# A change to a kernel

A Trainium2 kernel in raw Bass for eight cores. Each change is traced through the code before it is run; then its result is given, and at the end why.

## The inputs

From the reference program:

~~~python
D_MODEL = 2048
BATCH = 2
SEQ = 4096
DEPTH = 1
MIX_WIDTH = D_MODEL
A_WIDTH = MIX_WIDTH // 2
B_WIDTH = MIX_WIDTH - A_WIDTH
CHUNK = 128
A_HEAD_DIM = 128
A_HEADS = A_WIDTH // A_HEAD_DIM
POOL_WINDOWS = (2, 4, 8, 16)
B_GROUPS = len(POOL_WINDOWS)
B_GROUP_DIM = B_WIDTH // B_GROUPS
IN_WIDTH = 2 * A_WIDTH + B_WIDTH
D_FF = 4 * D_MODEL
EPS = 1e-6
kernel_name = "hybrid_sgu_pool_block"
def setup_inputs(seed: int = 0) -> dict:
    key = jax.random.key(seed)
    ks = jax.random.split(key, 16)
    f32 = jnp.float32
    x = jax.random.normal(ks[0], (BATCH, SEQ, D_MODEL), f32)
    g_mix = 1.0 + 0.05 * jax.random.normal(ks[1], (DEPTH, D_MODEL), f32)
    w_in = jax.random.normal(ks[2], (DEPTH, D_MODEL, IN_WIDTH), f32) * D_MODEL ** -0.5
    g_v = 1.0 + 0.05 * jax.random.normal(ks[3], (DEPTH, A_WIDTH), f32)
    w_s = jax.random.normal(ks[4], (DEPTH, A_HEADS, CHUNK, CHUNK), f32) * (0.5 * CHUNK ** -0.5)
    b_s = 1.0 + 0.1 * jax.random.normal(ks[5], (DEPTH, A_HEADS, CHUNK), f32)
    w_pool = jax.random.normal(ks[6], (DEPTH, B_GROUPS, B_GROUP_DIM, B_GROUP_DIM), f32) * B_GROUP_DIM ** -0.5
    pool_scale = 0.5 + 0.1 * jax.random.normal(ks[7], (DEPTH, B_WIDTH), f32)
    w_out = jax.random.normal(ks[8], (DEPTH, MIX_WIDTH, D_MODEL), f32) * MIX_WIDTH ** -0.5
    g_ffn = 1.0 + 0.05 * jax.random.normal(ks[9], (DEPTH, D_MODEL), f32)
    w_up = jax.random.normal(ks[10], (DEPTH, D_MODEL, D_FF), f32) * D_MODEL ** -0.5
    w_down = jax.random.normal(ks[11], (DEPTH, D_FF, D_MODEL), f32) * D_FF ** -0.5
    g_final = 1.0 + 0.05 * jax.random.normal(ks[12], (D_MODEL,), f32)
    return {"x": x, "g_mix": g_mix, "w_in": w_in, "g_v": g_v, "w_s": w_s,
            "b_s": b_s, "w_pool": w_pool, "pool_scale": pool_scale,
            "w_out": w_out, "g_ffn": g_ffn, "w_up": w_up, "w_down": w_down,
            "g_final": g_final}
~~~

## The kernel

This version passes the check below. Parts that the changes do not touch are left out, as marked.

~~~python
from contextlib import ExitStack
import numpy as np
import concourse.bass as bass
import concourse.mybir as mybir
from concourse.bass_utils import run_bass_kernel_spmd
F32 = mybir.dt.float32
BF16 = mybir.dt.bfloat16
AF = mybir.ActivationFunctionType
ALU = mybir.AluOpType
AX = mybir.AxisListType
NCORES = 8
D = 2048
TOK = 1024
SEQ = 4096
KC = 16
HALO = 16
ZL = TOK + HALO
DFF = 8192
EPS = 1e-6
# ... lines 20 to 26 stand in the diff
TL = 896
NRES = 6
SQ_DIRECT = KC - 2
X1_DIRECT = KC - 4
NOUT = 6
FIRST_KS = 10
NPLAIN = 3
STAT_K = 6
HALVES = ((0, 512), (512, 1024))
class Event:
    def __init__(self, sem, step, table, counting):
        self.sem, self.step, self.table, self.counting, self.now = sem, step, table, counting, 0
    def inc(self, *key):
        assert not self.counting or key not in self.table, key
        self.now += self.step
        self.table[key] = self.now
        return self.step
    def at(self, *key):
        return 1 if self.counting else self.table[key]
# ... lines 46 to 49 left out
def build_once(tables, counting):
    nc = bass.Bass("TRN2", target_bir_lowering=False, dynamic_dma_scratch_size=4096)
    stack = ExitStack()
    def event(name, step=1):
        return Event(stack.enter_context(nc.semaphore("s_" + name)), step, tables.setdefault(name, {}), counting)
    def landing(name):
        return event("dma_" + name, 16)
    def dram_in(name, shape):
        return nc.dram_tensor(name, list(shape), F32, kind="ExternalInput").ap()
    xT_d = dram_in("xT", [128 * KC * TOK])
    xh_d = dram_in("xh", [128, KC, HALO])
    def weight_in(name, ntiles):
        return dram_in(name, [ntiles, 128, KC * 128]).rearrange("n p (k c) -> p n k c", c=128)
    w_zc_d = dram_in("w_zc", [128 * KC * ZA * 128])
    w_zb_d = dram_in("w_zb", [ZA, 128, KS * 128])
    w_zd_d = dram_in("w_zd", [ZA, 128, (KC - KS) * 128])
    w_in_d = weight_in("w_in", 18)
    w_out_d = weight_in("w_out", 4)
    w_op_d = dram_in("w_op", [NOUT, 128, 2 * KC * 128])
    w_up_d = dram_in("w_up", [DFF // 256, 128, 2 * KC * 128])
    w_down_d = dram_in("w_down", [NFB * 8, 128, 2 * KC * 128])
    wsT_d = dram_in("wsT", [128, 8, 128])
    mask_d = dram_in("mask", [128, 8, 128])
    wpool_d = dram_in("wpool", [128, 4, 2, 256])
# ... lines 74 to 80 stand in the diff
        k1 = PIECES[PIECES.index(k0) + 1]
        return src[128 * width * k0:128 * width * k1].rearrange("(p k c) -> p k c", p=128, k=k1 - k0)
    def piece_of(k):
        return max(p for p in PIECES if p <= k)
    def whole(src):
        return src.rearrange("p (n k c) -> p n k c", n=2, c=128)
    def quarters(src):
        return src.rearrange("p (u k c) -> p u k c", u=4, c=128)
    def KD(k):
        return (k % 2) * 8 + k // 2
    def out_block(i, k0, nk):
        t0, t1 = PASSES[i]
        return out_d[:, KC * t0 + k0 * (t1 - t0):KC * t0 + (k0 + nk) * (t1 - t0)]
    B0 = 4224
    X0 = B0
    H0 = X0 + 66048
    S0 = H0 + 32768
    R0 = S0 + 32768
    A0 = R0 + 2 * 14336
    C0 = A0 + 24576
    cur = [C0]
    def sb(name, shape, dt, off):
        return nc.alloc_sbuf_tensor_at(name, list(shape), dt, offset=off)
    def calloc(name, shape, dt, nbytes):
        off = cur[0]
# ... lines 106 to 112 stand in the diff
    xr_mid = sb("xr_mid", [128, 8, TOK], F32, X0 + 16384)
    wx = sb("wx", [128, 2, KC, 128], BF16, X0 + 16384 + 6 * 4096)
    xr_h = sb("xr_h", [128, 8, TOK], F32, H0)
    hT = sb("hT", [128, KC, TOK], BF16, H0)
    vh = sb("vh", [128, 8, TOK], BF16, S0)
    vf = sb("vf", [128, 2, TOK], F32, S0 + 16384)
    sqv = sb("sqv", [128, 1024], F32, S0 + 24576)
    mtmp = sb("mtmp", [128, 2, 512], F32, S0 + 28672)
    h2T = sb("h2T", [128, KC, TOK], BF16, S0)
    hu_a = sb("hu_a", [128, 12, TOK], BF16, A0)
    hu_b = sb("hu_b", [128, 2, TOK], BF16, C0 + 4096)
    ringP = sb("ringP", [128, 4, KC, 128], BF16, X0 + 49664)
    ftmp0 = sb("ftmp0", [128, 3, 512], F32, X0 + 49664 + 8192)
# ... lines 126 to 128 left out
    rsr = sb("rsr", [1, TOK], F32, S0 + 16384)
    rs_hi = sb("rs_hi", [1, TOK], BF16, S0 + 20480)
    rs_lo = sb("rs_lo", [1, TOK], BF16, S0 + 22528)
    rs_lo2 = sb("rs_lo2", [1, TOK], BF16, S0 + 24576)
# ... lines 133 to 135 left out
    wstb = sb("wstb", [128, ZA, KS * 128], F32, R0 + 3 * 8192)
    wstd = sb("wstd", [128, ZA, (KC - KS) * 128], F32, S0)
    ringall = sb("ringall", [128, 2 * NSLOT, KC, 128], BF16, R0)
# ... lines 139 to 147 left out
    zpart = [sb("zpart%d" % i, [128, TOK], F32, C0 + 4096 * i) for i in range(2)]
    sqf = sb("sqf", [128, TOK], F32, C0)
    bs_t = calloc("bs_t", [128, 1024], F32, 4096)
    rstd_bc = calloc("rstd_bc", [128, TOK], F32, 4096)
    hx = sb("hx", [128, 3, 8, 512], BF16, cur[0])
    hx_end = cur[0] + 24704
    sqacc = sb("sqacc", [128, TOK], F32, cur[0])
    wpool = calloc("wpool", [128, 4, 2, 256], BF16, 4096)
    sq_end = [sb("sq_end%d" % i, [128, TOK], BF16, cur[0] + 2048 * i) for i in range(2)]
    wsT = calloc("wsT", [128, 8, 128], BF16, 2048)
    maskt = calloc("maskt", [128, 8, 128], BF16, 2048)
    sqr = calloc("sqr", [128, 2, TOK], BF16, 4096)
    xst_off = cur[0]
    xstage = [calloc("xstage%d" % i, [128, TOK], F32, 4160) for i in range(2)]
    tmpA = sb("tmpA", [128, ZL], F32, xst_off)
    xL = sb("xL", [128, D], F32, xst_off)
    zpart.append(sb("zpart2", [128, TOK], F32, xst_off))
    tmpB = sb("tmpB", [128, ZL], F32, xst_off + 4160)
    sqp = [sb("sqp%d" % i, [128, TOK], F32, xst_off + 4160 * i) for i in range(2)]
    sq_mid = [sb("sq_mid%d" % i, [128, TOK], BF16, xst_off + 4160 * i) for i in range(2)]
# ... lines 168 to 170 left out
    vecs = calloc("vecs", [128, 56], F32, 224)
    invc = calloc("invc", [128, 4, 16], F32, 256)
    xh = calloc("xh", [128, KC, HALO], F32, 1024)
# ... lines 174 to 186 left out
    GA, GB = (0, 1, 2), (3, 4, 5)
    def gain(g, k):
        return vecs[:, g + k:g + k + 1]
# ... lines 190 to 201 left out
    def slab2(n):
        return ringall[:, 2 * home(n):2 * home(n) + 2, :, :]
# ... lines 204 to 207 left out
    def job_banks(j):
        return 2 * (j % 3), 2 * (j % 3) + 1
    J_U, J_V, J_POOL, J_OUT, J_UP = 4, (12, 13, 14, 15, 18, 21, 24, 27), (16, 19, 22, 25), 28, 44
# ... lines 211 to 251 left out
        return dst[:, c, KD(k), :]
    def sq_slot(n, T):
        return sqr[:, n // 2, (n % 2) * 512:(n % 2) * 512 + T]
    BLOCKS = ((0, 4), (4, 2), (6, 4), (10, 4), (14, 2))
    OUTS = ((), (4, 8), (12,), (), ())
    LASTP = len(PASSES) - 1
    def w_cols(m0, n, k):
        dst, c = last_place(m0)
        return dst[:, c:c + n, KD(k), :]
    def xl_cols(m0, n):
        return xL[:, 128 * m0:128 * (m0 + n)]
    XL_TURNS = [(ga, gb, m0, n) for ga in range(4) for gb in range(4) for m0, n in ((0, 4), (4, 8), (12, 4))]
# ... lines 264 to 270 stand in the diff
    xr_in = [landing("xr%d" % i) for i in range(NOUT)]
    xs_in = [landing("xs%d" % i) for i in range(2)]
    outer_in = [landing("outer%d" % i) for i in range(2)]
# ... lines 274 to 283 stand in the diff
    halo_mm, halo_out, rs_split, col_mm, col_out = event("halo_mm"), event("halo_out"), event("rs_split"), event("col_mm"), event("col_out")
    pool_out = event("pool_out")
    u_mm, u_mul, u_gelu = event("u_mm"), event("u_mul"), event("u_gelu")
    ws_masked = event("ws_masked")
    v_mm, v_gelu, v_sq, v_mean, v_rs, v_norm = event("v_mm"), event("v_gelu"), event("v_sq"), event("v_mean"), event("v_rs"), event("v_norm")
    pm_mm, pm_s, pm_v = event("pm_mm"), event("pm_s"), event("pm_v")
    mix_mm, mix_add, mix_mul = event("mix_mm"), event("mix_add"), event("mix_mul")
    wo_mm, x1_out, h2_out, x1_sq, x1_acc, x1_hilo, x1_stat = (event("wo_mm"), event("x1_out"), event("h2_out"), event("x1_sq"), event("x1_acc"),
                                                             event("x1_hilo"), event("x1_stat"))
    up_mm, up_mul, up_sq, r2_ln, r2 = event("up_mm"), event("up_mul"), event("up_sq"), event("r2_ln"), event("r2")
    table_in, h_norm, h_sum, mx_sum = event("table_in"), event("h_norm"), event("h_sum"), event("mx_sum")
    w_sum, prod, copied, copy_sum, relu_s, act_s, comb, act_v, act_sum = (event("w_sum"), event("prod"), event("copied"), event("copy_sum"),
                                                                         event("relu_s"), event("act_s"), event("comb"), event("act_v"), event("act_sum"))
    t_mm, t_add, t_sq, t_acc, t_hilo, t_stat, t_ln, t_rstd, t_gain, t_out = (event("t_mm"), event("t_add"), event("t_sq"), event("t_acc"), event("t_hilo"),
                                                                            event("t_stat"), event("t_ln"), event("t_rstd"), event("t_gain"), event("t_out"))
    xl_turn, xl_mm, xl_add, xl_sq, xl_gain, xl_part, xl_ln, xl_rstd, xl_v, xl_s = (
        event("xl_turn"), event("xl_mm"), event("xl_add"), event("xl_sq"), event("xl_gain"), event("xl_part"), event("xl_ln"), event("xl_rstd"),
        event("xl_v"), event("xl_s"))
    def tensor_program(pe):
        def stat_x(k):
            if k % 2 == 0:
                pe.wait_ge(sq_v.sem, sq_v.at(k))
            else:
                pe.wait_ge(sq_s.sem, sq_s.at(k))
            pe.matmul(ps[:, 6, :], ones[:, :], sqr[:, k % 2, 0:512], start=(k == 0), stop=(k == KC - 1))
            pe.matmul(ps[:, 7, :], ones[:, :], sqr[:, k % 2, 512:1024], start=(k == 0), stop=(k == KC - 1)).then_inc(stat.sem, stat.inc(k))
        def wait_chunk(k):
            pe.wait_ge(w_cast.sem, w_cast.at(piece_of(k)))
            if k % 2 == 0:
# ... lines 313 to 319 stand in the diff
        for k in range(KS):
# ... lines 321 to 341 stand in the diff
                pe.wait_ge(ln_done.sem, ln_done.at(1))
# ... lines 343 to 350 stand in the diff
                pe.matmul(ps[:, b0, :], w(k), rhs(k)[:, 0:512], start=(k == 0), stop=(k == KC - 1))
                ins = pe.matmul(ps[:, b1, :], w(k), rhs(k)[:, 512:1024], start=(k == 0), stop=(k == KC - 1))
                if k == KC - 1:
                    last = ins
                if between is not None:
                    between(k)
            return last
        def halo_share(m0, m1, k):
            per = m1 - m0
            for i in range(per * k, per * k + per):
                m, c = m0 + i // KC, i % KC
                ins = pe.matmul(ps[:, 7, m * HALO:(m + 1) * HALO], ringall[:, m, c, :], hh[:, c, :], start=(c == 0), stop=(c == KC - 1))
            if k == KC - 1:
                ins.then_inc(halo_mm.sem, halo_mm.inc(m1 - 1))
        pe.wait_ge(z6_in.sem, z6_in.at())
        pe.wait_ge(z_out.sem, z_out.at(5, 1))
        pe.wait_ge(halo_sq.sem, halo_sq.at())
        pe.wait_ge(halo_h.sem, halo_h.at())
        pe.wait_ge(z_out.sem, z_out.at("sum", 0, 1))
        def beside_z6(k):
            ins = pe.matmul(ps[:, 6, 0:HALO], ones[:, :], sqh[:, k, :], start=(k == 0), stop=(k == KC - 1))
# ... lines 372 to 378 stand in the diff
                pe.wait_ge(halo_ln.sem, halo_ln.at())
            if k >= 8:
                i = k - 8
                for t in (rs_hi, rs_lo, rs_lo2):
                    ins = pe.matmul(ps[:, 6, i:i + 1], t[0:1, i * 128:(i + 1) * 128], ones[0:1, 0:1], start=(i == 0 and t is rs_hi), stop=(i == 7 and t is rs_lo2))
            if k == KC - 1:
# ... lines 385 to 391 stand in the diff
            if m % 2 == 0:
                pe.wait_ge(slot_in[home(n)].sem, slot_in[home(n)].at(n))
            if m == 0:
                pe.wait_ge(z_out.sem, z_out.at("sum", 2, 1))
            elif m < 3:
                pe.wait_ge(z_out.sem, z_out.at(5 + m, 1))
            else:
                pe.wait_ge(u_mul.sem, u_mul.at(m - 3, 1))
            proj(J_U + m, lambda k: slab(n, m % 2, k), lambda k: hT[:, k, :],
                 (lambda k: halo_share(6, 8, k)) if m == 0 else None).then_inc(u_mm.sem, u_mm.inc(m))
        def mixing(i):
            pe.wait_ge(v_norm.sem, v_norm.at(i))
# ... lines 404 to 415 left out
        for i in range(8):
# ... lines 417 to 420 left out
            b0, b1 = job_banks(J_V[i])
            for k in range(KC):
                lhsT = hT[:, k, i * 128:(i + 1) * 128]
                pe.matmul(ps[:, b0, :], lhsT, ringall[:, 6:10, k, :], start=(k == 0), stop=(k == KC - 1))
                ins = pe.matmul(ps[:, b1, :], lhsT, ringall[:, 0:4, k, :], start=(k == 0), stop=(k == KC - 1))
            ins.then_inc(v_mm.sem, v_mm.inc(i))
            if 3 <= i <= 6:
                g = i - 3
                if g == 0:
                    pe.wait_ge(cstp_in.sem, cstp_in.at("wpool"))
                pe.wait_ge(pool_out.sem, pool_out.at(2 * g + 1))
                for mmi in range(2):
# ... lines 433 to 437 left out
                    b0, b1 = job_banks(J_POOL[g] + mmi)
                    for kc in range(2):
                        lhsT = wpool[:, g, kc, mmi * 128:(mmi + 1) * 128]
# ... lines 441 to 447 left out
        def out_mm(m, ks, halves):
            banks = job_banks(J_OUT + m)
            for k in ks:
                for half in halves:
                    c0, c1 = HALVES[half]
                    ins = pe.matmul(ps[:, banks[half], :], wo_w(m, k), MIX(k)[:, c0:c1], start=(k == 8), stop=(k == 7))
# ... lines 454 to 474 left out
        def product(q, unit, bank, rhs, first, ks=range(8)):
            for p in ks:
                ins = pe.matmul(ps[:, bank, :], wslot[q % 2][:, unit, p, :], rhs(p), start=(first and p == 0), stop=(p == 7), skip_group_check=not first)
# ... lines 478 to 489 left out
        def fresh_pair(q, R):
            x, y, z, v = pair_banks(q)
            fb = PAIRS[q][1]
            first = ((3, 0, z, "z"), (4, 3, y, "y"), (1, 4, x, "x"), (6, 5, v, "v"))
            for n, unit, bank, name in first:
                wait_bank(q, name, bank)
            pe.wait_ge(w_sum.sem, w_sum.at(q, "all"))
            for ps_ in ([[p] for p in range(8)] if q == NOUT else [range(7), [7]]):
# ... lines 498 to 501 left out
                for n, unit, bank, name in first:
# ... lines 503 to 541 left out
        for f in range(2 * NPLAIN):
# ... lines 543 to 551 left out
            b0, b1 = job_banks(J_UP + f)
# ... lines 553 to 583 left out
        for i, (t0, t1) in enumerate(PASSES):
            for m in range(KC):
# ... lines 586 to 596 left out
                for k in range(FB):
# ... lines 598 to 603 left out
                    ins = pe.matmul(ps[:, t % 6, 0:t1 - t0], down_w(m, k), MIX(k)[:, t0:t1], start=(k == 0), stop=(k == FB - 1))
# ... lines 605 to 608 left out
            elif i == 1:
                pe.wait_ge(comb.sem, comb.at(NPAIR - 1, "z"))
            else:
                pe.wait_ge(t_ln.sem, t_ln.at(i - 2))
            tail_sum(i, [0, 1], True, False).then_inc(t_stat.sem, t_stat.inc(i, "acc"))
            pe.wait_ge(t_sq.sem, t_sq.at(i, KC - 2))
            tail_sum(i, [2], False, False).then_inc(t_stat.sem, t_stat.inc(i, "direct"))
        for j, (m0, n) in enumerate(BLOCKS):
            t = len(PASSES) * KC + j
            pe.wait_ge(t_add.sem, t_add.at(t - 6))
            for k in range(FB):
                if j == 0 and k == FIRST_KS:
                    end_sum(LASTP)
# ... lines 622 to 631 stand in the diff
                act.activation(out=hT[:, k, :], in_=xf[:, k, :], func=AF.Copy, scale=gain(G_MIX, k)).then_inc(h_s.sem, h_s.inc(k))
            else:
                if k >= 2:
                    act.wait_ge(stat.sem, stat.at(k - 2))
                act.activation(out=sqr[:, 1, :], in_=xf[:, k, :], func=AF.Square).then_inc(sq_s.sem, sq_s.inc(k))
# ... lines 637 to 643 stand in the diff
        act.wait_ge(const_set.sem, const_set.at("eps"))
        act.wait_ge(stat.sem, stat.at(KC - 1))
        for half, (c0, c1) in enumerate(HALVES):
            act.activation(out=rstd_bc[:, c0:c1], in_=ps[:, 6 + half, :], func=AF.Ln, bias=EPSB, scale=1.0 / D).then_inc(ln_done.sem, ln_done.inc(half))
        for half, (c0, c1) in enumerate(HALVES):
            act.wait_ge(ln_done.sem, ln_done.at(half))
            act.activation(out=rstd_bc[:, c0:c1], in_=rstd_bc[:, c0:c1], func=AF.Exp, scale=-0.5).then_inc(rstd.sem, rstd.inc(half))
        act.wait_ge(halo_stat.sem, halo_stat.at())
        act.activation(out=rstd_h[:, :], in_=ps[:, 6, 0:HALO], func=AF.Ln, bias=EPSB, scale=1.0 / D).then_inc(halo_ln.sem, halo_ln.inc())
        act.wait_ge(halo_ln.sem, halo_ln.at())
        act.activation(out=rstd_h[:, :], in_=rstd_h[:, :], func=AF.Exp, scale=-0.5).then_inc(halo_rstd.sem, halo_rstd.inc())
        act.wait_ge(col_mm.sem, col_mm.at())
        act.activation(out=rstd_col[:, :], in_=ps[:, 6, 0:8], func=AF.Copy).then_inc(col_out.sem, col_out.inc())
# ... lines 657 to 661 left out
        for i in range(8):
# ... lines 663 to 666 left out
            for hb in range(2):
                act.activation(out=vf[:, s, 512 * hb:512 * hb + 512], in_=ps[:, job_banks(J_V[i])[hb], :], func=AF.Gelu_apprx_tanh,
                               scale=rstd_col[:, i:i + 1]).then_inc(v_gelu.sem, v_gelu.inc(i, hb))
            if 3 <= i <= 6:
                g = i - 3
                act.wait_ge(pm_mm.sem, pm_mm.at(g))
                for mmi in range(2):
                    c = 2 * g + mmi
                    act.activation(out=pooled[:, c, 0:512], in_=ps[:, job_banks(J_POOL[g] + mmi)[0], :], func=AF.Copy,
# ... lines 676 to 680 left out
        def square_x1(m, c0=0, c1=TOK):
# ... lines 682 to 684 left out
        def halve_h(m, c0=0, c1=TOK):
# ... lines 686 to 774 left out
        def end_root(i):
            t0, t1 = PASSES[i]
            act.wait_ge(t_stat.sem, t_stat.at(i, "all"))
            act.activation(out=rstd_bc[:, t0:t1], in_=ps[:, 6 + i % 2, 0:t1 - t0], func=AF.Ln, bias=EPSB, scale=1.0 / D).then_inc(t_ln.sem, t_ln.inc(i))
            act.wait_ge(t_ln.sem, t_ln.at(i))
            act.activation(out=rstd_bc[:, t0:t1], in_=rstd_bc[:, t0:t1], func=AF.Exp, scale=-0.5).then_inc(t_rstd.sem, t_rstd.inc(i))
        for i, (t0, t1) in enumerate(PASSES):
            T = t1 - t0
            for m in range(KC):
# ... lines 784 to 786 left out
                if m == 0:
                    dst = sqacc[:, t0:t1]
# ... lines 789 to 798 left out
                act.activation(out=dst, in_=XR(m)[:, t0:t1], func=AF.Square).then_inc(t_sq.sem, t_sq.inc(i, m))
                if i == LASTP:
                    act.activation(out=XR(m)[:, t0:t1], in_=XR(m)[:, t0:t1], func=AF.Copy, scale=gain(G_FIN, m)).then_inc(t_gain.sem, t_gain.inc(m))
# ... lines 802 to 818 left out
    def vector_program(dve):
        dve.memset(ones[:, :], 1.0).then_inc(const_set.sem, const_set.inc("ones"))
        dve.memset(epst[:, :], EPS).then_inc(const_set.sem, const_set.inc("eps"))
        dve.memset(mhalf[:, :], -0.5).then_inc(const_set.sem, const_set.inc("mhalf"))
        def cast_chunk(k):
            k1 = PIECES[PIECES.index(k) + 1]
            m0 = 0 if k < KS else ZA
            dve.wait_ge(wc_in[k].sem, wc_in[k].at())
            dve.tensor_copy(out=ringall[:, m0:m0 + ZA, k:k1, :].rearrange("p n k c -> p k n c"),
                            in_=wstc[:, k:k1, :].rearrange("p k (n c) -> p k n c", n=ZA)).then_inc(w_cast.sem, w_cast.inc(k))
        def chunk(k):
            if k in wc_in:
                cast_chunk(k)
                dve.wait_ge(x_in[k].sem, x_in[k].at())
            if k % 2 == 0:
                if k >= 2:
                    dve.wait_ge(stat.sem, stat.at(k - 2))
# ... lines 836 to 853 stand in the diff
        for j in range(ZA):
# ... lines 855 to 861 stand in the diff
        dve.tensor_tensor(out=sqh[:, :, :], in0=xh[:, :, :], in1=xh[:, :, :], op=ALU.mult).then_inc(halo_sq.sem, halo_sq.inc())
# ... lines 863 to 869 stand in the diff
                    dve.wait_ge(za_s.sem, za_s.at(m))
                dve.tensor_tensor(out=dst, in0=ps[:, banks[half], :], in1=zpart[m][:, c0:c1], op=ALU.add).then_inc(z_out.sem, z_out.inc("sum", m, half))
                dve.wait_ge(z_out.sem, z_out.at("sum", m, half))
                dve.tensor_tensor(out=dst, in0=dst, in1=rstd_bc[:, c0:c1], op=ALU.mult).then_inc(z_out.sem, z_out.inc(m, half))
        def pooling(c):
            g = c // 2
            win = 2 << g
            E = zE[:, c, :]
            dve.wait_ge(halo_out.sem, halo_out.at(5 if c < 6 else 7))
            dve.tensor_tensor(out=tmpA[:, 1:ZL], in0=E[:, 1:ZL], in1=E[:, 0:ZL - 1], op=ALU.add).then_inc(pool_out.sem, pool_out.inc("add", c, 2))
            dve.wait_ge(pool_out.sem, pool_out.at("add", c, 2))
            src, dst = tmpA, tmpB
# ... lines 882 to 886 left out
                src, dst = dst, src
                sh *= 2
            dve.scalar_tensor_tensor(out=pooled[:, c, :], in0=src[:, HALO:ZL], scalar=1.0 / win, in1=E[:, HALO:ZL], op0=ALU.mult, op1=ALU.subtract)
            if c == 0:
                dve.wait_ge(halo_in.sem, halo_in.at("invc"))
            dve.tensor_tensor(out=ptmp[:, :], in0=src[:, HALO:2 * HALO], in1=invc[:, g, :], op=ALU.mult).then_inc(pool_out.sem, pool_out.inc("edge", c))
            dve.wait_ge(pool_out.sem, pool_out.at("edge", c))
            dve.tensor_tensor(out=pooled[:, c, 0:HALO], in0=ptmp[:, :], in1=E[:, HALO:2 * HALO], op=ALU.subtract).then_inc(pool_out.sem, pool_out.inc(c))
        def halo_evac(lo, hi):
            n = hi - lo
            dve.wait_ge(halo_mm.sem, halo_mm.at(hi - 1))
            dve.wait_ge(halo_rstd.sem, halo_rstd.at())
# ... lines 899 to 905 stand in the diff
            pooling(m - 6)
        for m in range(8):
            dve.wait_ge(u_mm.sem, u_mm.at(m))
            for half, (c0, c1) in enumerate(HALVES):
                if m > 0:
                    dve.wait_ge(u_gelu.sem, u_gelu.at(m - 1, half))
                dve.tensor_tensor(out=mtmp[:, half, :], in0=ps[:, job_banks(J_U + m)[half], :], in1=rstd_bc[:, c0:c1],
                                  op=ALU.mult).then_inc(u_mul.sem, u_mul.inc(m, half))
            if m < 6:
                pooling(2 + m)
        dve.wait_ge(cstp_in.sem, cstp_in.at("wpool"))
        dve.tensor_tensor(out=wsT[:, :, :], in0=wsT[:, :, :], in1=maskt[:, :, :], op=ALU.mult).then_inc(ws_masked.sem, ws_masked.inc())
        dve.wait_ge(cst_in.sem, cst_in.at("bs"))
# ... lines 919 to 926 left out
        for i in range(8):
            s = i % 2
            if 3 <= i <= 6:
                g = i - 3
                dve.wait_ge(pm_mm.sem, pm_mm.at(g))
                for mmi in range(2):
                    c = 2 * g + mmi
                    dve.tensor_scalar(out=pooled[:, c, 512:1024], in0=ps[:, job_banks(J_POOL[g] + mmi)[1], :], scalar1=gain(PSC, c), scalar2=None,
# ... lines 935 to 942 left out
        def x1_half(m, half):
# ... lines 944 to 947 left out
            dve.tensor_tensor(out=XR(m)[:, c0:c1], in0=ps[:, job_banks(J_OUT + m)[half], :], in1=(xstage[m] if m < 2 else XR(m))[:, c0:c1], op=ALU.add).then_inc(x1_out.sem, x1_out.inc(m, half))
# ... lines 949 to 1060 left out
        def plain_out(f):
            dve.wait_ge(up_mm.sem, up_mm.at(f))
            for half, (c0, c1) in enumerate(HALVES):
                if f > 0:
                    dve.wait_ge(up_sq.sem, up_sq.at(f - 1, half))
                dve.scalar_tensor_tensor(out=rtmp[:, half, :], in0=ps[:, job_banks(J_UP + f)[half], :], scalar=0.0, in1=rstd_bc[:, c0:c1],
# ... lines 1067 to 1133 left out
        def final_group(k0):
            t0, t1 = PASSES[LASTP]
            T = t1 - t0
            tiles = xr_mid[:, k0 - 4:k0, t0:t1] if 4 <= k0 < 12 else xr_h[:, k0 if k0 < 4 else k0 - 8:k0 + 4 if k0 < 4 else k0 - 4, t0:t1]
            dve.wait_ge(t_gain.sem, t_gain.at(k0 + 3))
            dve.tensor_tensor(out=tiles, in0=tiles, in1=rstd_bc[:, t0:t1].unsqueeze(1).broadcast_to([128, 4, T]), op=ALU.mult).then_inc(t_out.sem, t_out.inc(LASTP, k0))
        for i, (t0, t1) in enumerate(PASSES):
            T = t1 - t0
            for m in range(KC):
                t = i * KC + m
                dve.wait_ge(t_mm.sem, t_mm.at(t))
                dve.tensor_tensor(out=XR(m)[:, t0:t1], in0=XR(m)[:, t0:t1], in1=ps[:, t % 6, 0:T], op=ALU.add).then_inc(t_add.sem, t_add.inc(t))
                if 1 < m <= SQ_DIRECT:
                    dve.wait_ge(t_sq.sem, t_sq.at(i, m - 1))
                    dve.tensor_tensor(out=sqacc[:, t0:t1], in0=sqacc[:, t0:t1], in1=rtmp[:, (m - 1) % 2, 0:T], op=ALU.add).then_inc(t_acc.sem, t_acc.inc(i, m - 1))
                    dve.wait_ge(t_acc.sem, t_acc.at(i, m - 1))
                if m == SQ_DIRECT:
                    if i > 0:
                        dve.wait_ge(t_stat.sem, t_stat.at(i - 1, "acc"))
                    dve.tensor_copy(out=sq_slot(0, T), in_=sqacc[:, t0:t1]).then_inc(t_hilo.sem, t_hilo.inc(i, "hi"))
                    dve.wait_ge(t_hilo.sem, t_hilo.at(i, "hi"))
                    dve.tensor_tensor(out=sq_slot(1, T), in0=sqacc[:, t0:t1], in1=sq_slot(0, T), op=ALU.subtract).then_inc(t_hilo.sem, t_hilo.inc(i, "lo"))
# ... lines 1156 to 1164 left out
        for j, (m0, n) in enumerate(BLOCKS):
# ... lines 1166 to 1172 left out
            for k0 in OUTS[j]:
                final_group(k0)
        dve.wait_ge(xl_sq.sem, xl_sq.at(3))
        dve.tensor_reduce(out=ssL[:, 5:6], in_=ssL[:, 0:4], axis=AX.X, op=ALU.add).then_inc(xl_part.sem, xl_part.inc(0))
# ... lines 1177 to 1183 left out
    def gpsimd_program(pool):
        pool.wait_ge(b_cast.sem, b_cast.at(2))
        pool.wait_ge(wz_in[0].sem, wz_in[0].at("d"))
        pool.dma_start(out=ringall[:, 6, :, :], in_=w_in_d[:, 16, :, :]).then_inc(z6_in.sem, z6_in.inc())
        pool.wait_ge(wz_in[1].sem, wz_in[1].at("d"))
        pool.dma_start(out=ringall[:, 7, :, :], in_=w_in_d[:, 17, :, :]).then_inc(slot_in[3].sem, slot_in[3].inc(3))
# ... lines 1190 to 1197 left out
        pool.tensor_tensor(out=rsr[:, :], in0=rstd_bc[0:1, :], in1=rs_hi[:, :], op=ALU.subtract).then_inc(rs_split.sem, rs_split.inc("rest"))
        pool.wait_ge(rs_split.sem, rs_split.at("rest"))
# ... lines 1200 to 1204 left out
        pool.dma_start(out=wsT[:, :, :], in_=wsT_d[:, :, :]).then_inc(cstp_in.sem, cstp_in.inc("ws"))
        pool.dma_start(out=maskt[:, :, :], in_=mask_d[:, :, :]).then_inc(cstp_in.sem, cstp_in.inc("mask"))
        pool.dma_start(out=wpool[:, :, :, :], in_=wpool_d[:, :, :, :]).then_inc(cstp_in.sem, cstp_in.inc("wpool"))
# ... lines 1208 to 1219 left out
        pool.wait_ge(const_set.sem, const_set.at("mhalf"))
# ... lines 1221 to 1259 left out
        pool.wait_ge(prod.sem, prod.at(NPAIR - 2, 6))
        load_last(4)
        pool.wait_ge(prod.sem, prod.at(NPAIR - 1, 6))
        for j in (3, 5, 6, 7):
            load_last(j)
        pool.wait_ge(gf_in.sem, gf_in.at())
        for j, g0 in ((0, 0), (2, 4)):
            pool.wait_ge(xl_sq.sem, xl_sq.at(j))
            pool.tensor_tensor(out=xl_cols(g0, 4), in0=xl_cols(g0, 4), in1=gf_t[:, 128 * g0:128 * g0 + 512], op=ALU.mult).then_inc(xl_gain.sem, xl_gain.inc(g0))
    def sync_program(sp):
        for k0, k1 in zip(PIECES, PIECES[1:]):
            if k0 == KS:
# ... lines 1272 to 1283 stand in the diff
        sp.dma_start(out=bs_t[:, :], in_=bs_d[:, :]).then_inc(cst_in.sem, cst_in.inc("bs"))
        sp.wait_ge(pool_out.sem, pool_out.at(7))
        def load_x(dst, m, done, key):
            k0 = piece_of(m)
            sp.dma_start(out=dst, in_=piece(xT_d, TOK, k0)[:, m - k0, :]).then_inc(done.sem, done.inc(key))
        for m in range(2):
            load_x(xstage[m][:, :], m, xs_in[m], m)
        for m in range(4, 10):
            load_x(XR(m), m, xr_in[m // 2 - 2], m % 2)
        sp.wait_ge(v_mm.sem, v_mm.at(7))
        for m in range(2, 4):
            sp.wait_ge(xs_in[m % 2].sem, xs_in[m % 2].at(m % 2))
# ... lines 1296 to 1298 left out
        sp.wait_ge(wo_mm.sem, wo_mm.at(3, 1))
        for m in range(10, 12):
            load_x(XR(m), m, xr_in[m // 2 - 2], m % 2)
        sp.wait_ge(prod.sem, prod.at(NPAIR - 1, 6))
        sp.dma_start(out=gf_t[:, :], in_=gf_d[:, :]).then_inc(gf_in.sem, gf_in.inc())
        for i in range(LASTP):
            t0, t1 = PASSES[i]
            for m in range(KC):
                sp.wait_ge(t_out.sem, t_out.at(i, m))
                sp.dma_start(out=out_block(i, m, 1), in_=XR(m)[:, t0:t1]).then_inc(st_out.sem, st_out.inc(i, m))
        t0, t1 = PASSES[LASTP]
        for k0 in range(0, KC, 4):
            tiles = xr_mid[:, k0 - 4:k0, t0:t1] if 4 <= k0 < 12 else xr_h[:, k0 if k0 < 4 else k0 - 8:k0 + 4 if k0 < 4 else k0 - 4, t0:t1]
            sp.wait_ge(t_out.sem, t_out.at(LASTP, k0))
            sp.dma_start(out=out_block(LASTP, k0, 4).rearrange("p (m t) -> p m t", t=t1 - t0), in_=tiles).then_inc(st_out.sem, st_out.inc(LASTP, k0))
        for m0, n, done in ((14, 2, xl_v), (0, 4, xl_s), (8, 2, xl_v), (10, 4, xl_v)):
            sp.wait_ge(done.sem, done.at(m0))
            sp.dma_start(out=out_d[:, KC * TL + 128 * m0:KC * TL + 128 * (m0 + n)], in_=xl_cols(m0, n)).then_inc(st_out.sem, st_out.inc("rows", m0))
        sp.wait_ge(st_out.sem, st_out.at("rows", 10))
        sp.wait_ge(sta_out.sem, sta_out.at())
# ... lines 1319 to 1336 left out
def _host_inputs(x, g_mix, w_in, g_v, w_s, b_s, w_pool, pool_scale, w_out, g_ffn, w_up, w_down, g_final):
    f32 = np.float32
    x = np.asarray(x, f32)
    def tiles(w):
        w = np.asarray(w, f32)[0]
        kb, nt = w.shape[0] // D, w.shape[1] // 128
        w = w.reshape(kb, KC, 128, nt, 128).transpose(0, 3, 2, 1, 4)
        return np.ascontiguousarray(w.reshape(kb * nt, 128, KC * 128))
    w_in2, w_out2, w_up2, w_down2 = tiles(w_in), tiles(w_out), tiles(w_up), tiles(w_down)
    def in_pairs(w, order):
        n = w.shape[0] // 2
        w = w.reshape(n, 2, 128, KC, 128)[:, :, :, order, :]
        return np.ascontiguousarray(w.transpose(0, 2, 1, 3, 4).reshape(n, 128, 2 * KC * 128))
# ... lines 1350 to 1353 left out
    def pieces(a):
        return np.concatenate([np.ascontiguousarray(a[:, k0:k1]).ravel() for k0, k1 in zip(PIECES, PIECES[1:])])
    def by_chunk(w):
        n = w.shape[0]
        return np.ascontiguousarray(w.reshape(n, 128, KC, 128).transpose(1, 2, 0, 3).reshape(128, KC, n * 128))
    w_zc = pieces(np.concatenate([by_chunk(w_in2[16:16 + ZA])[:, :KS], by_chunk(w_in2[16 + ZA:22])[:, KS:]], axis=1))
    w_zb = np.ascontiguousarray(w_in2[16 + ZA:22][:, :, :KS * 128])
    w_zd = np.ascontiguousarray(w_in2[16:16 + ZA][:, :, KS * 128:])
    w_in2 = np.ascontiguousarray(np.concatenate([w_in2[:16], w_in2[22:]]))
    def chunked(a):
        return np.ascontiguousarray(a.T.reshape(KC, 128, a.shape[0]).transpose(1, 0, 2))
    wsT = np.ascontiguousarray(np.asarray(w_s, f32)[0].transpose(2, 0, 1))
    s_idx = np.arange(128)[:, None, None]
    t_idx = np.arange(128)[None, None, :]
    mask = np.ascontiguousarray(np.broadcast_to((s_idx <= t_idx), (128, 8, 128)).astype(f32))
    wpool = np.ascontiguousarray(np.asarray(w_pool, f32)[0].reshape(4, 2, 128, 256).transpose(2, 0, 1, 3))
    gvt = np.ascontiguousarray(np.broadcast_to(np.asarray(g_v, f32)[0][None, :], (128, 1024)))
    bst = np.ascontiguousarray(np.broadcast_to(np.asarray(b_s, f32)[0].reshape(1, 1024), (128, 1024)))
    gft = np.ascontiguousarray(np.broadcast_to(np.asarray(g_final, f32)[None, :], (128, D)))
    vecs = np.zeros((128, 56), f32)
    vecs[:, 0:16] = np.asarray(g_mix, f32)[0].reshape(16, 128).T
    vecs[:, 16:32] = np.asarray(g_ffn, f32)[0].reshape(16, 128).T
# ... lines 1376 to 1388 stand in the diff
        else:
            xh = chunked(x[b, t0 - HALO:t0, :])
            cnt = np.broadcast_to(wins[:, None], (4, HALO))
# ... lines 1392 to 1397 stand in the diff
    return in_maps
def kernel(x, g_mix, w_in, g_v, w_s, b_s, w_pool, pool_scale, w_out, g_ffn, w_up, w_down, g_final):
    in_maps = _host_inputs(x, g_mix, w_in, g_v, w_s, b_s, w_pool, pool_scale, w_out, g_ffn, w_up, w_down, g_final)
    nc = build_program()
    res = run_bass_kernel_spmd(nc, in_maps, core_ids=list(range(NCORES)))
    out = np.empty((2, SEQ, D), np.float32)
    for c in range(NCORES):
        b, q = divmod(c, 4)
        o = np.asarray(res.results[c]["outT"], np.float32)
        for t0, t1 in PASSES:
            blk = o[:, KC * t0:KC * t1].reshape(128, KC, t1 - t0)
            out[b, q * TOK + t0:q * TOK + t1, :] = blk.transpose(2, 1, 0).reshape(t1 - t0, D)
        out[b, q * TOK + TL:(q + 1) * TOK, :] = o[:, KC * TL:]
    return out
~~~

## The check

Each version is built for the chip and then run in the instruction-level simulator with its race detector on. The run must end, and the outputs must be finite and agree with the reference within bounds. A version can fail by a data race, a semaphore race, a deadlock, NaN or inf, wrong values, a read of memory that it has not written, or a refusal by the build. The simulator fills memory that was never written with NaN and refuses most reads of bytes that still belong to an earlier tile.

## Change 1, to the kernel above

~~~diff
--- before.py
+++ after.py
@@ -20,7 +20,7 @@
 NSLOT = 5
 ZA = 3
 KS = 7
-PIECES = [0, 1, 2, 3, 4, 5, 6, KS, 9, 11, 13, 15, 16]
+PIECES = [0, 1, 2, 3, 4, 5, 6, KS, 9, 11, 13, 14, 15, 16]
 FB = 16
 NFB = DFF // (FB * 128)
 PASSES = ((0, 448), (448, 704), (704, 896))
@@ -74,7 +74,7 @@
     gv_d = dram_in("gvt", [128, 1024])
     bs_d = dram_in("bst", [128, 1024])
     gf_d = dram_in("gft", [128, D])
-    vecs_d = dram_in("vecs", [128, 56])
+    x0v_d = dram_in("x0v", [128, 56 + TOK])
     invc_d = dram_in("invc", [128, 4, 16])
     out_d = nc.dram_tensor("outT", [128, KC * TOK], F32, kind="ExternalOutput").ap()
     def piece(src, width, k0):
@@ -106,7 +106,8 @@
         cur[0] += (nbytes + 31) // 32 * 32
         assert cur[0] <= 229344, cur[0]
         return sb(name, shape, dt, off)
-    xf = sb("xf", [128, KC, TOK], F32, X0)
+    xv = sb("xv", [128, 56 + KC * TOK], F32, X0)
+    xf = xv[:, 56:].rearrange("p (k t) -> p k t", t=TOK)
     uT = sb("uT", [128, 8, TOK], BF16, X0)
     zE = sb("zE", [128, 8, ZL], F32, X0 + 16384)
     pooled = sb("pooled", [128, 8, TOK], BF16, X0 + 49664)
@@ -264,7 +265,7 @@
     x_in = {k: landing("x%d" % k) for k in PIECES[:-1]}
     wc_in = {k: landing("wc%d" % k) for k in PIECES[:-1]}
     wz_in = [landing("wz%d" % j) for j in range(ZA)]
-    vecs_in, halo_in, cst_in, cstp_in = landing("vecs"), landing("halo"), landing("cst"), landing("cstp")
+    halo_in, cst_in, cstp_in = landing("halo"), landing("cst"), landing("cstp")
     z6_in, wo01_in, wx_in, gf_in = landing("z6"), landing("wo01"), landing("wx"), landing("gf")
     slot_in = [landing("slot%d" % i) for i in range(NSLOT)]
     wf_in, ringP_in = [landing("wf%d" % i) for i in range(2)], [landing("ringP%d" % i) for i in range(2)]
@@ -274,10 +275,10 @@
     inner_in = [landing("inner%d" % i) for i in range(2)]
     wlast_in = [landing("last%d" % j) for j in range(8)]
     st_out, sta_out = landing("st"), landing("sta")
-    const_set = event("const_set")
+    const_set, vecs_set = event("const_set"), event("vecs_set")
     w_cast, b_cast, d_cast = event("w_cast"), event("b_cast"), event("d_cast")
     h_s, h_v, sq_s, sq_v, stat = event("h_s"), event("h_v"), event("sq_s"), event("sq_v"), event("stat")
-    za, za_s, za_v, zb, zc, z_late = event("za"), event("za_s"), event("za_v"), event("zb"), event("zc"), event("z_late")
+    z_mm, za_s, za_v = event("z_mm"), event("za_s"), event("za_v")
     ln_done, rstd = event("ln_done"), event("rstd")
     z_out, halo_h, halo_sq, halo_stat, halo_ln, halo_rstd = (event("z_out"), event("halo_h"), event("halo_sq"), event("halo_stat"),
                                                              event("halo_ln"), event("halo_rstd"))
@@ -313,7 +314,7 @@
                 pe.wait_ge(h_s.sem, h_s.at(k))
             else:
                 pe.wait_ge(h_v.sem, h_v.at(k))
-        def z_mm(m, banks, k, first, end):
+        def z_products(m, banks, k, first, end):
             pe.matmul(ps[:, banks[0], :], ringall[:, m, k, :], hT[:, k, 0:512], start=(k == first), stop=(k == end))
             return pe.matmul(ps[:, banks[1], :], ringall[:, m, k, :], hT[:, k, 512:1024], start=(k == first), stop=(k == end))
         pe.wait_ge(const_set.sem, const_set.at("ones"))
@@ -321,21 +322,21 @@
             stat_x(k)
             wait_chunk(k)
             for m in GA:
-                ins = z_mm(m, job_banks(m), k, 0, KS - 1)
+                ins = z_products(m, job_banks(m), k, 0, KS - 1)
                 if k == KS - 1:
-                    ins.then_inc(za.sem, za.inc(m))
+                    ins.then_inc(z_mm.sem, z_mm.inc("first", m))
         for j in range(ZA):
             pe.wait_ge(b_cast.sem, b_cast.at(j))
             pe.wait_ge(za_s.sem, za_s.at(j))
             pe.wait_ge(za_v.sem, za_v.at(j))
             for k in range(KS):
-                z_mm(GB[j], job_banks(j), k, 0, KC - 1)
+                z_products(GB[j], job_banks(j), k, 0, KC - 1)
         for k in range(KS, KC):
             stat_x(k)
             wait_chunk(k)
             for j in range(ZA):
-                ins = z_mm(GB[j], job_banks(j), k, 0, KC - 1)
-        ins.then_inc(zb.sem, zb.inc())
+                ins = z_products(GB[j], job_banks(j), k, 0, KC - 1)
+        ins.then_inc(z_mm.sem, z_mm.inc("middle"))
         for j, banks in enumerate(((6, 7), job_banks(0), job_banks(1))):
             pe.wait_ge(d_cast.sem, d_cast.at(j))
             if j == 0:
@@ -343,8 +344,8 @@
             else:
                 pe.wait_ge(z_out.sem, z_out.at(GB[j - 1], 1))
             for k in range(KS, KC):
-                ins = z_mm(j, banks, k, KS, KC - 1)
-            ins.then_inc(zc.sem, zc.inc(j))
+                ins = z_products(j, banks, k, KS, KC - 1)
+            ins.then_inc(z_mm.sem, z_mm.inc("rest", j))
         def proj(j, w, rhs, between=None):
             b0, b1 = job_banks(j)
             for k in range(KC):
@@ -372,7 +373,7 @@
             if k == KC - 1:
                 ins.then_inc(halo_stat.sem, halo_stat.inc())
             halo_share(0, 6, k)
-        proj(2, lambda k: ringall[:, 6, k, :], lambda k: hT[:, k, :], beside_z6).then_inc(z_late.sem, z_late.inc(6))
+        proj(2, lambda k: ringall[:, 6, k, :], lambda k: hT[:, k, :], beside_z6).then_inc(z_mm.sem, z_mm.inc("late", 6))
         def beside_z7(k):
             if k == 8:
                 pe.wait_ge(rs_split.sem, rs_split.at("lo2"))
@@ -385,7 +386,7 @@
                 ins.then_inc(col_mm.sem, col_mm.inc())
         pe.wait_ge(slot_in[3].sem, slot_in[3].at(3))
         pe.wait_ge(z_out.sem, z_out.at("sum", 1, 1))
-        proj(3, lambda k: ringall[:, 7, k, :], lambda k: hT[:, k, :], beside_z7).then_inc(z_late.sem, z_late.inc(7))
+        proj(3, lambda k: ringall[:, 7, k, :], lambda k: hT[:, k, :], beside_z7).then_inc(z_mm.sem, z_mm.inc("late", 7))
         pe.wait_ge(halo_out.sem, halo_out.at(5))
         for m in range(8):
             n = 4 + m // 2
@@ -622,10 +623,9 @@
                 ins = pe.matmul(ps[:, t % 6, 0:128 * n], MIX(k)[:, TL:TOK], w_cols(m0, n, k), start=(k == 0), stop=(k == FB - 1))
             ins.then_inc(xl_mm.sem, xl_mm.inc(j))
     def scalar_program(act):
-        act.dma_start(out=vecs[:, :], in_=vecs_d[:, :]).then_inc(vecs_in.sem, vecs_in.inc())
         act.wait_ge(const_set.sem, const_set.at("eps"))
         act.activation(out=rstd_h[:, 0:1], in_=epst[:, :], func=AF.Square).then_inc(table_in.sem, table_in.inc("first"))
-        act.wait_ge(vecs_in.sem, vecs_in.at())
+        act.wait_ge(vecs_set.sem, vecs_set.at())
         def chunk(k):
             act.wait_ge(x_in[piece_of(k)].sem, x_in[piece_of(k)].at())
             if k % 2 == 0:
@@ -637,7 +637,7 @@
         for k in range(KS):
             chunk(k)
         for m in GA:
-            act.wait_ge(za.sem, za.at(m))
+            act.wait_ge(z_mm.sem, z_mm.at("first", m))
             act.activation(out=zpart[m][:, 0:512], in_=ps[:, job_banks(m)[0], :], func=AF.Copy).then_inc(za_s.sem, za_s.inc(m))
         for k in range(KS, KC):
             chunk(k)
@@ -836,18 +836,20 @@
                 dve.tensor_tensor(out=sqr[:, 0, :], in0=xf[:, k, :], in1=xf[:, k, :], op=ALU.mult).then_inc(sq_v.sem, sq_v.inc(k))
             else:
                 if k == 1:
-                    dve.wait_ge(vecs_in.sem, vecs_in.at())
+                    dve.wait_ge(vecs_set.sem, vecs_set.at())
                 dve.tensor_scalar(out=hT[:, k, :], in0=xf[:, k, :], scalar1=gain(G_MIX, k), scalar2=None, op0=ALU.mult).then_inc(h_v.sem, h_v.inc(k))
         def z_half(m, half, bank):
             c0, c1 = HALVES[half]
             dve.wait_ge(rstd.sem, rstd.at(half))
             dve.tensor_tensor(out=zE[:, m, HALO + c0:HALO + c1], in0=ps[:, bank, :], in1=rstd_bc[:, c0:c1], op=ALU.mult).then_inc(z_out.sem, z_out.inc(m, half))
+        dve.wait_ge(x_in[0].sem, x_in[0].at())
+        dve.tensor_copy(out=vecs[:, :], in_=xv[:, 0:56]).then_inc(vecs_set.sem, vecs_set.inc())
         for k in range(KS):
             chunk(k)
         for j in range(ZA):
             dve.wait_ge(wz_in[j].sem, wz_in[j].at("b"))
             dve.tensor_copy(out=ringall[:, ZA + j, 0:KS, :], in_=wstb[:, j, :].rearrange("p (k c) -> p k c", c=128)).then_inc(b_cast.sem, b_cast.inc(j))
-            dve.wait_ge(za.sem, za.at(j))
+            dve.wait_ge(z_mm.sem, z_mm.at("first", j))
             dve.tensor_copy(out=zpart[j][:, 512:1024], in_=ps[:, job_banks(j)[1], :]).then_inc(za_v.sem, za_v.inc(j))
         for k in range(KS, KC):
             chunk(k)
@@ -855,7 +857,7 @@
             dve.wait_ge(wz_in[j].sem, wz_in[j].at("d"))
             dve.tensor_copy(out=ringall[:, j, KS:KC, :], in_=wstd[:, j, :].rearrange("p (k c) -> p k c", c=128)).then_inc(d_cast.sem, d_cast.inc(j))
             if j == 0:
-                dve.wait_ge(zb.sem, zb.at())
+                dve.wait_ge(z_mm.sem, z_mm.at("middle"))
             z_half(GB[j], 0, job_banks(j)[0])
             z_half(GB[j], 1, job_banks(j)[1])
         dve.wait_ge(halo_in.sem, halo_in.at("invc"))
@@ -863,7 +865,7 @@
         dve.tensor_tensor(out=hh[:, :, :], in0=xh[:, :, :], in1=vecs[:, G_MIX:G_MIX + KC].unsqueeze(2).broadcast_to([128, KC, HALO]),
                           op=ALU.mult).then_inc(halo_h.sem, halo_h.inc())
         for m, banks in enumerate(((6, 7), job_banks(0), job_banks(1))):
-            dve.wait_ge(zc.sem, zc.at(m))
+            dve.wait_ge(z_mm.sem, z_mm.at("rest", m))
             for half, (c0, c1) in enumerate(HALVES):
                 dst = zE[:, m, HALO + c0:HALO + c1]
                 if half == 0:
@@ -899,7 +901,7 @@
             dve.tensor_tensor(out=zE[:, lo:hi, 0:HALO], in0=ps[:, 7, lo * HALO:hi * HALO].rearrange("p (m t) -> p m t", m=n),
                               in1=rstd_h[:, :].unsqueeze(1).broadcast_to([128, n, HALO]), op=ALU.mult).then_inc(halo_out.sem, halo_out.inc(hi - 1))
         for m in (6, 7):
-            dve.wait_ge(z_late.sem, z_late.at(m))
+            dve.wait_ge(z_mm.sem, z_mm.at("late", m))
             z_half(m, 0, job_banks(m - 4)[0])
             z_half(m, 1, job_banks(m - 4)[1])
             halo_evac(*((0, 6) if m == 6 else (6, 8)))
@@ -1272,12 +1274,15 @@
                 for j in range(ZA):
                     sp.dma_start(out=wstb[:, j, :], in_=w_zb_d[j]).then_inc(wz_in[j].sem, wz_in[j].inc("b"))
             sp.dma_start(out=wstc[:, k0:k1, :], in_=piece(w_zc_d, ZA * 128, k0)).then_inc(wc_in[k0].sem, wc_in[k0].inc())
-            sp.dma_start(out=xf[:, k0:k1, :], in_=piece(xT_d, TOK, k0)).then_inc(x_in[k0].sem, x_in[k0].inc())
-        sp.dma_start(out=xh[:, :, :], in_=xh_d[:, :, :]).then_inc(halo_in.sem, halo_in.inc("xh"))
-        sp.dma_start(out=invc[:, :, :], in_=invc_d[:, :, :]).then_inc(halo_in.sem, halo_in.inc("invc"))
+            if k0 == 0:
+                sp.dma_start(out=xv[:, 0:56 + TOK], in_=x0v_d[:, :]).then_inc(x_in[k0].sem, x_in[k0].inc())
+            else:
+                sp.dma_start(out=xf[:, k0:k1, :], in_=piece(xT_d, TOK, k0)).then_inc(x_in[k0].sem, x_in[k0].inc())
         sp.wait_ge(w_cast.sem, w_cast.at(piece_of(KC - KS - 1)))
         for j in range(ZA):
             sp.dma_start(out=wstd[:, j, :], in_=w_zd_d[j]).then_inc(wz_in[j].sem, wz_in[j].inc("d"))
+        sp.dma_start(out=xh[:, :, :], in_=xh_d[:, :, :]).then_inc(halo_in.sem, halo_in.inc("xh"))
+        sp.dma_start(out=invc[:, :, :], in_=invc_d[:, :, :]).then_inc(halo_in.sem, halo_in.inc("invc"))
         sp.wait_ge(z_out.sem, z_out.at(1, 1))
         sp.wait_ge(slot_in[4].sem, slot_in[4].at(4))
         sp.dma_start(out=gv_t[:, :], in_=gv_d[:, :]).then_inc(cst_in.sem, cst_in.inc("gv"))
@@ -1376,13 +1381,14 @@
     vecs[:, 32:48] = np.asarray(g_final, f32).reshape(16, 128).T
     vecs[:, 48:56] = np.asarray(pool_scale, f32)[0].reshape(8, 128).T
     common = {"w_in": w_in2, "w_zc": w_zc, "w_zb": w_zb, "w_zd": w_zd, "w_out": np.ascontiguousarray(w_out2[:4]), "w_op": w_op, "w_up": w_up2, "w_down": w_down2, "wsT": wsT, "mask": mask,
-              "wpool": wpool, "gvt": gvt, "bst": bst, "gft": gft, "vecs": vecs}
+              "wpool": wpool, "gvt": gvt, "bst": bst, "gft": gft}
     in_maps = []
     wins = np.array([2, 4, 8, 16], f32)
     for c in range(NCORES):
         b, q = divmod(c, 4)
         t0 = q * TOK
-        xT = pieces(chunked(x[b, t0:t0 + TOK, :]))
+        xc = chunked(x[b, t0:t0 + TOK, :])
+        xT = pieces(xc)
         if q == 0:
             xh = np.zeros((128, KC, HALO), f32)
             cnt = np.minimum(np.arange(HALO, dtype=f32)[None, :] + 1.0, wins[:, None])
@@ -1392,6 +1398,7 @@
         invc = np.ascontiguousarray(np.broadcast_to((1.0 / cnt).astype(f32)[None], (128, 4, HALO)))
         m = dict(common)
         m["xT"] = xT
+        m["x0v"] = np.concatenate([vecs, xc[:, 0, :]], axis=1)
         m["xh"] = xh
         m["invc"] = invc
         in_maps.append(m)
~~~

### Trace

1. The diff, in order.
- `PIECES` gains a boundary at 14, so piece 13..15 becomes 13 and 14.
- DRAM input `vecs` [128,56] becomes `x0v` [128, 56+1024].
- `xf` becomes a view of `xv` [128, 56+16384] F32 at X0, starting 56 floats in.
- Landing `vecs_in` goes and event `vecs_set` arrives. `za, zb, zc, z_late` merge into `z_mm`.
- Tensor program: the helper `z_mm` is renamed `z_products`; increments go to `z_mm` under "first", "middle", "rest" and "late".
- ScalarE: its DMA of `vecs` is removed, its waits are renamed.
- VectorE: a copy `xv[:, 0:56]` to `vecs` is added, its waits are renamed.
- Sync: piece 0 loads `x0v`; the `xh` and `invc` DMAs move behind the `wstd` DMAs.
- Host: `x0v` is built and `vecs` leaves `common`.

2. `PIECES`. Landings are built by `{k: landing(...) for k in PIECES[:-1]}`, so `x14` and `wc14` exist. Sync loops over `zip(PIECES, PIECES[1:])`: trip 0 loads 0..1, the trip at 7 loads 7..9, then 13..14, 14..15 and 15..16. On VectorE `chunk(14)` finds 14 in `wc_in`, casts `ringall[:, 3:6, 14:15, :]`, waits `x_in[14]`, and squares `xf[:, 14, :]`. `chunk(13)` now casts only 13..14. On TensorE `wait_chunk(14)` waits for `w_cast.at(piece_of(14))` = the cast of 14. ScalarE waits `x_in[piece_of(14)]`. Host `pieces` and device `piece` both take offsets 128*width*k0 from the same list: for xT, piece 14 starts at 128*1024*14 on both sides. `load_x` uses the same `piece_of`, so it stays consistent. Every consumer of chunk 14 waits on its own landing.

3. Semaphore count. Added: two landings, `vecs_set`, `z_mm`. Removed: `vecs_in`, `za`, `zb`, `zc`, `z_late`. The net is one fewer, so the 256 that the Trainium skill's overview gives per core are no nearer.

4. The layout of `xv`. It holds 4*(56+16384) = 65760 bytes from X0, and `H0 = X0 + 66048`, so 288 bytes remain before `hT`. Chunk k occupies X0+224+4096k. Chunk 15 now ends at X0+65760 instead of X0+65536. Does anything early live in those last 224 bytes? Among printed tiles only `pooled` and `ringP` (both X0+49664..66048) reach there. `pooled` is written from `pooling(0)` on, behind the "middle" wait; `ringP` holds later weights. Lines 126 to 128 and 139 to 147 may place other tiles and are left out.

5. The shift against `zE` (X0+16384..49664). The first write is `z_half(3, 0, ...)`, behind the "middle" wait and `rstd`. TensorE reaches "middle" only after `wait_chunk(15)` and `stat_x(15)`, having taken `h_s`/`h_v` and `sq_v`/`sq_s` for every k. So all reads of `xf` are complete before any `zE` byte changes, whichever chunk now lies there. `uT` at X0 comes later still, from the U projections. The 224 byte shift opens no overlap.

6. `vecs`: who writes it first? Sync issues `sp.dma_start(out=xv[:, 0:56 + TOK], in_=x0v_d[:, :])`, both sides [128,1080] F32, increment 16 on `x_in[0]`. VectorE does `dve.wait_ge(x_in[0].sem, ...)`, then copies [128,56] to `vecs` and increments `vecs_set`. Both operands are F32 in SBUF, and the 224 byte offset is a multiple of 4. ScalarE waits `vecs_set` before its first `gain`. VectorE waits `vecs_set` at k == 1 before its own `gain`; the Trainium skill's VectorE page warns that a read after a write on one engine still needs a semaphore, and this wait supplies it. `hh` reads `vecs` later on the same engine, after that wait. The columns keep their order: host `np.concatenate([vecs, xc[:, 0, :]], axis=1)` puts 56 vector columns first, then chunk 0 as [128,1024], the bytes that `xf[:, 0, :]` reads.

7. Can the new VectorE wait stall the start? Before it VectorE only sets constants, and sync's first loop trip issues `wc` 0 and `x0v` without waiting on VectorE. ScalarE's earlier wait is on `const_set` "eps", which VectorE sets ahead of the new wait. No cycle forms. Overwriting `xv[:, 0:56]` later by `uT` follows the copy, since ScalarE passed `vecs_set`.

8. The merged `z_mm`. Increments in TensorE order: "first" 0,1,2 at 1,2,3 (at k == 6); "middle" 4; "rest" 0,1,2 at 5,6,7; "late" 6 at 8, 7 at 9. All ride on matmuls of one engine. Could a later matmul raise the count before an earlier one ends? The TensorE page states that matmuls start and complete in program order, so value v means exactly the first v marks. Waits: ScalarE 1,2,3; VectorE 1,2,3 among the `zpart` copies, then 4, then 5,6,7, then 8,9. Each matches its former event. No key repeats, so the assertion in `inc` holds.

9. Names. A nested `z_mm` function would have hidden the event. All four calls (GA, GB below KS, GB above KS, the rest) now say `z_products`, so `z_mm.sem` resolves to the event. Printed uses of the old names are all replaced.

10. PSUM banks around the renamed waits. `zpart` copies read `job_banks(j)`; TensorE reuses them after `za_s.at(j)` and `za_v.at(j)`, as written. The "rest" group on banks 6 and 7 has its wait in line 343, left out; the diff leaves it untouched.

11. Halo loads moved. Sync first waits `w_cast.at(piece_of(8))` = cast 7, whose inputs (pieces up to 7) sync has already issued; then the `wstd` DMAs; then `xh` (16) and `invc` (32). Is any reader ahead of them? VectorE waits `halo_in.at("invc")` = 32 before `sqh` and `hh`. Both DMAs must have landed for 32, so their mutual order is irrelevant. VectorE reaches that wait after `d_cast`, which needs `wstd`, issued earlier on sync, and after the "middle" and `rstd` waits, none of which needs the halo. TensorE's "rest" groups need `d_cast` too, not the halo. No loop closes. `xh` and `invc` are `calloc` tiles with no printed overlay.

12. ScalarE's removed DMA carried no wait. Its table warm-up still depends on "eps" only, and the new wait stands where the old one stood.

13. DRAM. `xT` keeps chunk 0, which `load_x(xstage[0], 0, ...)` still reads. `m["x0v"]` supplies the declared input per core, and `vecs` is dropped on both sides.

14. Weighing. No fault was found. The riskiest new access is the VectorE copy feeding `vecs`, closed by `dve.wait_ge(x_in[0].sem, x_in[0].at())` and the `vecs_set` waits on ScalarE and at k == 1. Next is the shared `z_mm`, closed by in-order matmul completion. What remains open is an unseen early tile in the 224 bytes above the old end of `xf`, for which no printed line speaks. The forecast is a pass.

Verdict before the run: it passes the check (chance of passing: 90 in 100).

### Result

The version passed the check. It also gave the right result on a Trainium2 chip.

## Why change 1 passed

A near version read memory that it had not written, or went out of bounds:

~~~text
RuntimeError: Attempt to read data for sbuf tensor xf_44 (id: 7) accessed memory that's potentially conflicting with
  - xv_43 (line 103, 
~~~

From that version to this one:

~~~diff
--- before.py
+++ after.py
@@ -107,6 +107,6 @@
         assert cur[0] <= 229344, cur[0]
         return sb(name, shape, dt, off)
-    xv = sb("xv", [128, 56 + TOK], F32, X0)
-    xf = sb("xf", [128, KC, TOK], F32, X0 + 224)
+    xv = sb("xv", [128, 56 + KC * TOK], F32, X0)
+    xf = xv[:, 56:].rearrange("p (k t) -> p k t", t=TOK)
     uT = sb("uT", [128, 8, TOK], BF16, X0)
     zE = sb("zE", [128, 8, ZL], F32, X0 + 16384)
@@ -1276,5 +1276,5 @@
             sp.dma_start(out=wstc[:, k0:k1, :], in_=piece(w_zc_d, ZA * 128, k0)).then_inc(wc_in[k0].sem, wc_in[k0].inc())
             if k0 == 0:
-                sp.dma_start(out=xv[:, :], in_=x0v_d[:, :]).then_inc(x_in[k0].sem, x_in[k0].inc())
+                sp.dma_start(out=xv[:, 0:56 + TOK], in_=x0v_d[:, :]).then_inc(x_in[k0].sem, x_in[k0].inc())
             else:
                 sp.dma_start(out=xf[:, k0:k1, :], in_=piece(xT_d, TOK, k0)).then_inc(x_in[k0].sem, x_in[k0].inc())
~~~

The easiest place to break is piece 0. One DMA now lands both the 56 vector columns and chunk 0, and the chunk is then read as `xf[:, 0, :]`. Here `xf = xv[:, 56:].rearrange("p (k t) -> p k t", t=TOK)` is a view of the tensor that the DMA writes, so writer and readers share one tensor. `x_in[0]` orders them.

The near version declared `xv` as [128, 56 + TOK] at X0 and a separate `xf` at X0 + 224. Bytes X0+224 to X0+4320 then belonged to two tensors. The DMA wrote them under `xv`, and chunk 0 was read under `xf`. The message says just that: a read of `xf_44` "accessed memory that's potentially conflicting with" `xv_43`. The rule comes from the message and the check's description: the simulator refuses most reads through one tensor of bytes that another tensor last wrote. The addresses and the data would have been the same.

The other risks close in code. VectorE waits `x_in[0]` before it copies `vecs`. ScalarE, and VectorE at `k == 1`, wait `vecs_set`. The counts on `z_mm` rise in the order of the matmuls, which the Trainium skill's TensorE page says complete in program order.

The trace in hindsight. The forecast was right. Step 6 decided it: it matched the DMA's [128,1080] to the vector columns and to the bytes of `xf[:, 0, :]`, and step 4 treated `xf` as part of `xv`. Neither says that reading under the writer's tensor is what the check requires, which is the near version's fault.

Step 10 is false on one point. It calls line 343 left out, but the listing prints that wait between the two hunks, as `pe.wait_ge(ln_done.sem, ln_done.at(1))`. It holds the "rest" group off banks 6 and 7 until ScalarE's two `AF.Ln` reads of them are done, so the order that step 10 left open is in the printed code. Recounted: 65760 bytes, 288 left before H0, one semaphore fewer, `z_mm` at 1 to 9, `halo_in` at 32.

Step 4 left lines 126 to 128 and 139 to 147 open. The pass settles the doubt about an unseen tile in the last 224 bytes for the simulator, and the chip run also gave right values.

To carry over. When one DMA is made to fill bytes that were two tensors, check that every reader uses the tensor the DMA writes, or a view of it, since this simulator refused a read through a second tensor declared over the same bytes.
